# A change to a kernel

A Trainium2 kernel in Tile. Each change is traced through the code before it is run; then its result is given, and at the end why.

## The inputs

From the reference program:

~~~python
D_MODEL = 1024
BATCH = 1
SEQ = 512
DEPTH = 2
N_MIXERS = 2
N_LAYERS_A = (DEPTH + 1) // 2
N_LAYERS_B = DEPTH // 2
EPS = 1e-6
N_MOD = 6
MLA_HEADS = 16
Q_LORA = 512
KV_LORA = 256
QK_NOPE = 64
QK_ROPE = 32
V_HEAD = 64
ROPE_THETA = 10000.0
Q_BLOCK = 128
MASK_VALUE = -1e30
GDN_HEADS = 8
GDN_DK = 128
GDN_DV = 128
CONV_K = 4
CHUNK = 64
D_FF = 2816
N_EXPERTS = 8
TOP_K = 2
D_FF_EXPERT = 1408
MLA_IN = Q_LORA + KV_LORA + QK_ROPE
GDN_QKV = 2 * GDN_HEADS * GDN_DK + GDN_HEADS * GDN_DV
GDN_IN = GDN_QKV + GDN_HEADS * GDN_DV + 2 * GDN_HEADS
DEPTH_2 = 1
HEAD_DIM = 64
N_BRANCHES = 4
BRANCH_WIDTH = 256
RWKV_HEADS = 4
RWKV_WIDTH = RWKV_HEADS * HEAD_DIM
RWKV_DECAY_RANK = 64
RWKV_ICL_RANK = 64
RWKV_GATE_RANK = 128
RWKV_DECAY_SCALE = 0.606531
RWKV_LN_EPS = 64e-5
RWKV_COLS = 3 * RWKV_WIDTH + RWKV_DECAY_RANK + RWKV_ICL_RANK + RWKV_GATE_RANK
DIL_PATTERNS = ((128, 1), (512, 4), (2048, 16))
DIL_GROUPS = 3
DIL_HEADS_PER_GROUP = 4
DIL_QKV = DIL_HEADS * HEAD_DIM
def setup_inputs(seed=0):
    out = dict(first_inputs(seed))
    for name, value in second_inputs(seed + 1).items():
        if name != "x":
            out[name + "_2"] = value
    return out
def setup_inputs(seed=0):
    import zlib
    import numpy as np
    out = dict(_drawn_inputs(seed))
    spreads = {}
    factors = {'mla_q_norm': 6.69}
    for name, (base, spread) in spreads.items():
        noise = np.random.default_rng([zlib.crc32(name.encode()), seed]).standard_normal(out[name].shape)
        drawn = base * np.exp(spread * noise) if base else spread * noise
        out[name] = __import__('jax').numpy.asarray(drawn.astype(out[name].dtype))
    for name, factor in factors.items():
        out[name] = (out[name] * factor).astype(out[name].dtype)
    return out
~~~

## The kernel

This version passes the check below. Parts that the changes do not touch are left out, as marked.

~~~python
import math
from contextlib import ExitStack, contextmanager
import numpy as np
import concourse.bass as bass
import concourse.tile as tile
from concourse import mybir
F32 = mybir.dt.float32
F32R = mybir.dt.float32r
BF16 = mybir.dt.bfloat16
I32 = mybir.dt.int32
U8 = mybir.dt.uint8
U32 = mybir.dt.uint32
AF = mybir.ActivationFunctionType
ALU = mybir.AluOpType
AX = mybir.AxisListType
PSUM = bass.MemoryType.PSUM
P = 128
D = 1024
S = 512
KT = D // P
EPS = 1e-6
NEG = -1e30
class Rows:
    SPEC = [
# ... lines 25 to 34 left out
def const_table():
# ... lines 36 to 42 left out
    first = d < 16
    t["phase"] = np.where(is_cos, math.pi / 2, np.where(first, math.pi, 0.0)).astype(np.float32)[:, None]
    t["turn"] = np.where(is_cos, 0.25, np.where(first, 0.5, 0.0)).astype(np.float32)[:, None]
    sel = np.zeros((P, P), np.float32)
# ... lines 47 to 59 left out
    t["expert"] = np.broadcast_to(np.arange(8, dtype=np.float32), (P, 8)).copy()
    t["slotbase"] = np.broadcast_to(np.arange(8, dtype=np.float32) * Net.CAP - 1, (P, 8)).copy()
    place = np.zeros((P, 8), np.float32)
    place[:, 0::2] = ii[:, None]
# ... lines 64 to 92 left out
def is_mask(name):
    return name.startswith("lev")
IN_PHASE = ("rel", "rel0", "rel2", "hsel", "upto256", "cmask", "ropesel")
class Net:
    def __init__(self, ctx, tc, a, tslots=12):
        self.ctx, self.tc, self.nc, self.a = ctx, tc, tc.nc, a
        self.cp = ctx.enter_context(tc.tile_pool(name="cp", bufs=1))
        self.wp = ctx.enter_context(tc.tile_pool(name="wp", bufs=2))
        self.tp = ctx.enter_context(tc.tile_pool(name="tp", bufs=tslots))
        self.hp = ctx.enter_context(tc.tile_pool(name="hp", bufs=16))
        self.dp = ctx.enter_context(tc.tile_pool(name="dp", bufs=1, space=bass.MemoryType.DRAM))
        self.sp = ctx.enter_context(tc.tile_pool(name="sp", bufs=4))
        self.psg = ctx.enter_context(tc.tile_pool(name="psg", bufs=4, space=PSUM))
        self.psm = ctx.enter_context(tc.tile_pool(name="psm", bufs=4, space=PSUM))
# ... lines 107 to 110 left out
    def nm(self, s):
        self.n += 1
        return f"{self.stage}_{s}_{self.n}"
    def t(self, dtype=F32, name="t"):
        return self.tp.tile([P, 512], dtype, tag="t", name=self.nm(name))
    @contextmanager
    def phase(self, name, **tags):
        with self.tc.tile_pool(name=name, bufs=1) as pool:
            self.php, self.phb = pool, tags
            yield
            self.php, self.phb = None, {}
    def L(self, tag, dtype=F32, name=None):
        return self.php.tile([P, 512], dtype, tag=tag, bufs=self.phb[tag], name=self.nm(name or tag))
    def H(self, dtype=F32R):
        return self.hp.tile([P, 512], dtype, tag="h", name=self.nm("h"))
    def pg(self):
        return self.psg.tile([P, 512], F32, tag="g", name=self.nm("pg"))
    def pm(self):
        return self.psm.tile([P, 512], F32, tag="m", name=self.nm("pm"))
    def small(self, cols, tag=None, bufs=2, dtype=F32):
        return self.sp.tile([P, cols], dtype, tag=tag or f"s{cols}", bufs=bufs, name=self.nm("s"))
    def once(self, cols, tag, dtype=F32, bufs=1):
        return self.php.tile([P, cols], dtype, tag=tag, bufs=bufs, name=self.nm(tag))
    def p128(self):
        return self.small(P, "p128", 8)
    def setup(self):
# ... lines 137 to 144 left out
        cst = self.cp.tile([P, width], F32, name="cst")
# ... lines 146 to 150 left out
    def setup_rest(self):
# ... lines 152 to 156 left out
        masks = self.cp.tile([P, off - m0], U8, name="masks")
# ... lines 158 to 165 left out
        self.identr = self.cp.tile([P, P], F32R, name="identr")
        nc.vector.tensor_copy(self.identr, self.ident)
        hs = self.phase_const("hsel", self.t(name="hsel"))
        self.hselr = self.cp.tile([P, 256], F32R, name="hselr")
        nc.vector.tensor_copy(self.hselr, hs)
    def vectors(self, g, queue):
        nc = self.nc
        spec = Rows.SPEC[g]
        rows = sum(n for _, n in spec)
# ... lines 175 to 181 left out
        vt = self.cp.tile([P, rows], F32, name=f"vec{g}")
# ... lines 183 to 187 left out
    def phase_const(self, name, dst):
        o, w = self.coff[name]
        self.nc.scalar.dma_start(dst[:, :w], self.a["cst"][:, o:o + w])
        return dst[:, :w]
# ... lines 192 to 210 left out
    def load_x(self, x):
        nc = self.nc
        self.x = [self.cp.tile([P, S], F32, name=f"x{k}") for k in range(KT)]
# ... lines 214 to 225 left out
    def store_x(self, out):
        nc = self.nc
        for half in range(2):
            for b in range(4):
                ps = self.pg()
                for k in range(4):
                    nc.tensor.transpose(ps[:, k * P:(k + 1) * P],
                                        self.x[half * 4 + k][:, b * P:(b + 1) * P], self.ident)
                o = self.t(name="xout")
                (nc.vector.tensor_copy if half and b % 2 else nc.scalar.copy)(o, ps)
                nc.sync.dma_start(out[0, b * P:(b + 1) * P, half * 512:(half + 1) * 512], o)
# ... lines 237 to 249 left out
    def split_new(self, src, bias=None, tag="h"):
        if tag == "h":
            hi, lo = self.H(), self.H()
        else:
            hi, lo = self.L(tag, F32R), self.L(tag, F32R)
        self.split(src, hi, lo, bias)
        return hi, lo
    def wraw(self, nk, nco):
        own = self.phb.get("raw", 0)
        self.nraw += 1
        if self.nraw % (own + 2) < own:
            r = self.php.tile([P, nk * nco], F32, tag="raw", bufs=own, name=self.nm("raw"))
        else:
            r = self.wp.tile([P, nk * nco], F32, tag="raw", bufs=2, name=self.nm("raw"))
        return r.rearrange("p (k c) -> p k c", k=nk)
    def wpair(self, nk, nco):
        own = self.phb.get("w", 0)
        self.npair += 1
        pool, bufs = (self.php, own) if self.npair % (own + 2) < own else (self.wp, 2)
        h = pool.tile([P, nk * nco], F32R, tag="wh", bufs=bufs, name=self.nm("wh"))
        l = pool.tile([P, nk * nco], F32R, tag="wl", bufs=bufs, name=self.nm("wl"))
        return h.rearrange("p (k c) -> p k c", k=nk), l.rearrange("p (k c) -> p k c", k=nk)
    def load_w(self, src):
        raw = self.wraw(src.shape[0] // P, src.shape[1])
        self.wq.dma_start(raw, src.rearrange("(k p) c -> p k c", p=P))
        return raw
    def split_w(self, src, engine=None):
        wh, wl = self.wpair(src.shape[1], src.shape[2])
        self.split(src, wh, wl, engine=engine)
        return wh, wl
    def mm3(self, ps, lh, ll, rh, rl, start, stop):
        mm = self.nc.tensor.matmul
        mm(ps, lh, rh, start=start, stop=False)
        mm(ps, lh, rl, start=False, stop=False)
        mm(ps, ll, rh, start=False, stop=stop)
    @staticmethod
    def kcuts(nk):
        cuts, k0, parts = [], 0, -(-nk // 8)
        for i in range(parts):
            n = -(-(nk - k0) // (parts - i))
            cuts.append((k0, n))
            k0 += n
        return cuts
    def unit(self, src, c0):
        cw = min(256, src.shape[1] - c0)
        return cw, [(k0, self.load_w(src[k0 * P:(k0 + n) * P, c0:c0 + cw]))
                    for k0, n in self.kcuts(src.shape[0] // P)]
    def warm(self, src, raw=None):
        cw, raws = (src.shape[1], [(0, raw)]) if raw is not None else self.unit(src, 0)
        own, self.phb["w"] = self.phb.get("w", 0), 0
        self.warmed = cw, raws, [self.split_w(raw[:, :, m:m + P]) for m in range(0, cw, P) for _, raw in raws]
        self.phb["w"] = own
# ... lines 302 to 319 left out
    def sumsq_begin(self):
        return []
    def sumsq_add(self, st, src, engine=None):
        nc = self.nc
        sq = self.t(name="sq" if st else "acc")
        nc.scalar.activation(sq, src, AF.Square)
        if len(st) == 2:
            (engine or nc.vector).tensor_tensor(st[0], st[0], st[1], ALU.add)
            st.pop()
        st.append(sq)
    def rsqrt_small(self, src, scale, eps, n, tag, bufs=2):
# ... lines 331 to 342 left out
    def rstd_cols(self, st, n, eps=EPS):
        nc = self.nc
        ps = self.pm()
        for b in range(4):
            for i, sq in enumerate(st):
                nc.tensor.matmul(ps[:, b * P:(b + 1) * P], sq[:, b * P:(b + 1) * P], self.ones,
                                 start=(i == 0), stop=(i == len(st) - 1))
        return self.rsqrt_small(ps.rearrange("p (b c) -> p b c", b=4)[:, :, 0], 1.0 / n, eps, 4, "rs")
    def rstd_bc(self, st, n, eps=EPS):
        r = self.rstd_cols(st, n, eps)
        return self.bcast_cols(r), r
    def bcast_cols(self, r):
        nc = self.nc
        dg, rb = self.t(name="diag"), self.pm()
        for b in range(4):
            c = slice(b * P, (b + 1) * P)
            nc.vector.tensor_scalar(dg[:, c], self.ident, r[:, b:b + 1], None, ALU.mult)
            nc.tensor.matmul(rb[:, c], self.ones, dg[:, c], start=True, stop=True)
        return rb
    def norm_split(self, tiles, st, n, gain, bias=None, eps=EPS, tag="h", rb=None):
        nc = self.nc
        if rb is None:
            rb, _ = self.rstd_bc(st, n, eps)
        out = []
        for k, x in enumerate(tiles):
            h = self.t(name="hf")
            nc.vector.scalar_tensor_tensor(h, x, gain[:, k:k + 1], rb, ALU.mult, ALU.mult)
            out.append(self.split_new(h, None if bias is None else bias[:, k:k + 1], tag))
        return out
    def cond(self):
        nc = self.nc
        self.sc = self.cp.tile([P, 8], F32, name="silu_c")
        nc.scalar.activation(self.sc, self.v["c"], AF.Silu)
        self.mod = [self.cp.tile([P, 48], F32, name=f"mod{l}") for l in range(2)]
        self.gain = [[self.cp.tile([P, 8], F32, name=f"gain{l}{i}") for i in range(2)] for l in range(2)]
    def ada(self, l, part, share=False):
        nc = self.nc
        acc = []
        def step(k):
# ... lines 382 to 384 left out
            for j in range(2):
                for q in range(2):
                    r = raw[:, j, q * 512:(q + 1) * 512]
                    c = self.sc[:, k + j:k + j + 1]
                    if k + j == 0:
                        acc.append(self.pm() if share and q else
                                   self.wp.tile([P, 512], F32, tag="ada", bufs=2, name=self.nm("ada")))
# ... lines 392 to 416 left out
    def adas(self, l, parts):
        return [f for p in parts for f in self.ada(l, p)]
    def run(self, steps):
        for f in steps:
            f()
    def later(self, steps):
        self.background += steps
    def step(self):
        if self.background:
            self.background.pop(0)()
    def drain(self):
        while self.background:
            self.step()
    def shift(self, l, i):
        return self.mod[l][:, 24 * i:24 * i + 8]
    def gate(self, l, i):
        return self.mod[l][:, 24 * i + 16:24 * i + 24]
    def x_stats(self):
        st = self.sumsq_begin()
        for k in range(KT):
            self.sumsq_add(st, self.x[k])
        return st
    def residual(self, gate, st):
        nc = self.nc
        def evac(m, ps):
            nc.vector.scalar_tensor_tensor(self.x[m], ps, gate[:, m:m + 1], self.x[m], ALU.mult, ALU.add)
            if st is not None:
                self.sumsq_add(st, self.x[m])
        return evac
    def rope_tables(self):
# ... lines 447 to 460 left out
        for c in (c1, c2, c3):
            nc.vector.scalar_tensor_tensor(ang, n, -c, ang, ALU.mult, ALU.add)
        nc.vector.tensor_scalar(ang, ang, self.k["phase"], None, ALU.add)
        nc.vector.tensor_scalar(ang, ang, -3.1415925, 3.1415925, ALU.max, ALU.min)
        tab = self.L("c")
# ... lines 466 to 473 left out
    def add_max(self, out, ps, bias, mx):
        self.nc.vector.tensor_tensor_reduce(out, ps, bias, 1.0, -3e38, ALU.add, ALU.max, mx)
    def mla(self, h):
# ... lines 477 to 483 left out
        def keep(st, base):
            def evac(m, ps):
                x = self.L("lat")
                nc.scalar.activation(x, ps, AF.Copy)
                self.sumsq_add(st, x)
                lat[base + m] = x
            return evac
        def split_cuts(wh, wl, raw, cuts):
            for d_, s_, n in cuts:
                self.split(raw[:, :, s_:s_ + n], wh[:, :, d_:d_ + n], wl[:, :, d_:d_ + n])
        st_kv = self.sumsq_begin()
        self.gemm(w_in[:, 512:768], h, keep(st_kv, 4))
        raw = self.load_w(w_in[:, 768:800])
# ... lines 497 to 545 left out
        def softmax(hd, wh, wl):
# ... lines 547 to 555 left out
            for i in range(4):
                N = (i + 1) * P
# ... lines 558 to 584 left out
        held = None
# ... lines 586 to 604 left out
            def ev_g(m, ps):
                g = gt[m] = self.t(name="silu")
                if rstd is None:
                    nc.scalar.activation(g, ps, AF.Silu)
                    return
                t = self.t(name="gate")
                nc.vector.tensor_tensor(t, ps, rstd, ALU.mult)
                nc.scalar.activation(g, t, AF.Silu)
                nc.gpsimd.tensor_tensor(g, g, rstd, ALU.mult)
            def ev_u(m, ps):
                t = self.t(name="gu")
                nc.vector.tensor_tensor(t, gt[m], ps, ALU.mult)
                act.append(self.split_new(t, tag="act"))
# ... lines 618 to 620 left out
    def mla_block(self, rb):
        self.stage = "norm1"
        self.warm(self.a["mla_w_in"][0][:, 512:768])
        h = self.norm_split(self.x, None, D, self.gain[0][0], self.shift(0, 0), rb=rb)
        self.later(self.adas(0, range(2, 5)))
        with self.phase("mla", k=18, v=8, lat=10, c=5):
            oT = self.mla(h)
            self.stage = "mlaout"
            st = self.sumsq_begin()
            self.gemm(self.a["mla_w_out"][0], oT, self.residual(self.gate(0, 0), st))
        return st
    def ffn1(self, st):
# ... lines 633 to 639 left out
        F = 2816
        with self.phase("ffn1", act=36):
            self.stage = "ffn1"
            self.later([self.diff_constants])
# ... lines 644 to 650 left out
    def split_rows(self, src, n):
        hi, lo = self.t(F32R, "rh"), self.t(F32R, "rl")
        self.split(src, hi[:n], lo[:n])
        return hi, lo
    def bcast_row(self, rows, k, n):
        ps = self.pm()
        pick = self.identr[:n, k:k + 1].broadcast_to([n, P])
        self.nc.tensor.matmul(ps, pick, rows[0][:n, :], start=True, stop=False)
        self.nc.tensor.matmul(ps, pick, rows[1][:n, :], start=False, stop=True)
        return ps
    def rows_to_cols(self, src, n):
        nc = self.nc
        t, ps = self.t(name="rows"), self.pm()
        nc.vector.tensor_copy(t[:n], src)
        for b in range(4):
            nc.tensor.transpose(ps[:, b * n:(b + 1) * n], t[:n, b * P:(b + 1) * P], self.ident[:n, :n])
        return ps[:, :4 * n]
    def cols_to_rows(self, src, n):
        ps = self.pm()
        for b in range(4):
            self.nc.tensor.transpose(ps[:n, b * P:(b + 1) * P], src[:, b * n:(b + 1) * n], self.ident)
        return self.split_rows(ps[:n], n)
    def rsqrt_rows(self, src, n, scale, eps):
        return self.cols_to_rows(self.rsqrt_small(self.rows_to_cols(src, n), scale, eps, 4 * n, f"rq{n}"), n)
# ... lines 675 to 679 left out
        def v3(t):
            return t.rearrange("p (c i) -> p c i", c=4)
        def put(dst, src, mask):
            m = self.k[mask].unsqueeze(1).broadcast_to([P, 4, P])
            nc.vector.copy_predicated(v3(dst), m, v3(src))
# ... lines 685 to 728 left out
    def gdn(self, h):
        nc, a = self.nc, self.a
        mm = nc.tensor.matmul
        H = 8
        w_in = a["gdn_w_in"][0]
        cw = self.v["gdn_conv_w"]
        Q, K, V = {}, {}, {}
# ... lines 736 to 778 left out
            def sm(name):
                return self.once(32, name)
            def v8(t):
                return t.rearrange("p (c f) -> p c f", c=4)
            def rep(t):
                return t.unsqueeze(1).broadcast_to([P, 4, 8])
# ... lines 785 to 823 left out
        def project(g):
            sums = self.pm()
            self.gemm(w_in[:, g * 512:(g + 1) * 512], h, evac(Q, g * 4, sums, 0))
            if g == 0:
                of_token.extend(decay())
            self.gemm(w_in[:, 1024 + g * 512:1024 + (g + 1) * 512], h, evac(K, 8 + g * 4, sums, 4))
            rows = self.rsqrt_rows(sums[:8, :], 8, 1.0, EPS)
            self.gemm(w_in[:, 2048 + g * 512:2048 + (g + 1) * 512], h, evac(V, 16 + g * 4))
            return rows
        def core(g, rrow):
            beta, nbeta, gc, neg, ksc, egl, gcr = of_token
            heads = range(g * 4, g * 4 + 4)
            XT, AT, KS, NT = {}, {}, {}, {}
# ... lines 837 to 923 left out
        def ev_z(m, ps):
            zs[m] = self.L("A")
            nc.scalar.activation(zs[m], ps, AF.Silu)
# ... lines 927 to 935 left out
    def split_rows_psum(self, ps, n):
        r = self.t(name="rows")
        self.nc.vector.tensor_copy(r[:n], ps[:n])
        return self.split_rows(r[:n], n)
    def gdn_block(self, st):
# ... lines 941 to 944 left out
        self.later(self.adas(1, (5,)))
        with self.phase("gdn", A=24, B=12):
            self.moe_tables()
            y = self.gdn(h)
# ... lines 949 to 953 left out
            def ev(m, ps):
                res(m, ps)
                if m:
                    product(m - 1)
# ... lines 958 to 960 left out
    CAP = 3 * P
    NOVER = 2
    NSLOT = 8 * CAP + NOVER * P
    def router_begin(self):
# ... lines 965 to 968 left out
        def per_k(t):
            return t.unsqueeze(2).broadcast_to([P, KT, 8])
# ... lines 971 to 977 left out
        self.rbias = self.cp.tile([P, 8], F32, name="rbias")
        nc.vector.tensor_copy(self.rbias, ps[:, :8])
        acc = self.pm()
        def product(k):
            nc.tensor.matmul(acc[:8, :], w3[:, k, :], self.x[k], start=(k == 0), stop=(k == KT - 1))
        return acc, product
    def route(self, logits, rstd):
# ... lines 985 to 991 left out
        def sm(name, cols=32, dtype=F32):
            return self.once(cols, "ro" + name, dtype)
        def v8(t):
            return t.rearrange("p (c f) -> p c f", c=4)
        def over_tokens(t):
            return t.unsqueeze(1).broadcast_to([P, 4, 8])
# ... lines 998 to 1019 left out
        mm(ps2[:, :8], self.ones, tot, start=True, stop=True)
        mine = sm("mine")
        nc.vector.tensor_tensor(mine, sel, ps[:, :32], ALU.mult)
        cnt, nov, cum, tmp = sm("cnt", 8), sm("nov", 8), sm("cum", 8), sm("tmp", 8)
        nc.vector.tensor_copy(cnt, ps2[:, :8])
        yield mine
        cnti = sm("cnti", 8, I32)
        nc.vector.tensor_copy(cnti, cnt)
        yield cnti
        cap = self.CAP
        nc.vector.tensor_scalar(nov, cnt, cap + 0.5, None, ALU.is_ge)
        nc.vector.tensor_copy(cum, nov)
        for d in (1, 2, 4):
            nc.vector.tensor_copy(tmp, cum)
            nc.vector.tensor_tensor(cum[:, d:], cum[:, d:], tmp[:, :8 - d], ALU.add)
        items = sm("items", 8)
        for i in range(self.NOVER):
            nc.vector.tensor_scalar(tmp, cum, float(i), None, ALU.is_le)
            nc.vector.tensor_reduce(items[:, i:i + 1], tmp, AX.X, ALU.add)
        nc.vector.tensor_copy(items[:, 7:8], cum[:, 7:8])
        nc.vector.memset(items[:, self.NOVER:7], 0.0)
        itemi = sm("itemi", 8, I32)
        nc.vector.tensor_scalar(itemi, items, 7.0, None, ALU.min)
        nc.vector.tensor_tensor(tmp, cum, nov, ALU.subtract)
        nc.vector.tensor_scalar(tmp, tmp, float(P), 7.0 * cap - 1, ALU.mult, ALU.add)
        nc.vector.tensor_tensor(tmp, tmp, self.k["slotbase"], ALU.subtract)
        over, sl = sm("over"), sm("sl")
        nc.vector.tensor_scalar(over, mine, cap + 0.5, None, ALU.is_ge)
        nc.vector.tensor_tensor(v8(over), v8(over), over_tokens(tmp), ALU.mult)
        nc.vector.tensor_tensor(sl, over, mine, ALU.add)
        nc.vector.tensor_tensor(v8(sl), v8(sl), over_tokens(self.k["slotbase"]), ALU.add)
        slots, slotf = [sm("slot0", 4, I32), sm("slot1", 4, I32)], []
        for j in range(2):
            nc.vector.tensor_tensor(oh[j], oh[j], sl, ALU.mult)
            f = sm(f"slotf{j}", 4)
            nc.vector.tensor_reduce(f, v8(oh[j]), AX.X, ALU.add)
            nc.vector.tensor_copy(slots[j], f)
            slotf.append(f)
        wt = [sm("w0", 4), sm("w1", 4)]
        nc.vector.tensor_tensor(wt[1], v8(mx)[:, :, 1], v8(mx)[:, :, 0], ALU.subtract)
        nc.scalar.activation(wt[1], wt[1], AF.Exp)
        den = sm("den", 4)
        nc.vector.tensor_scalar(den, wt[1], 1.0, None, ALU.add)
        nc.vector.reciprocal(wt[0], den)
        nc.vector.tensor_tensor(wt[1], wt[1], wt[0], ALU.mult)
        yield slots, slotf, wt, itemi
    def token_lists(self, picks, n):
        nc = self.nc
        ps = self.pm()
        for b, marks in enumerate(picks):
            for i, (m, c) in enumerate(marks):
                nc.tensor.matmul(ps[:, 2 * b:2 * b + 2], m, self.placeb[:, 2 * c:2 * c + 2], start=(i == 0),
                                 stop=(i == len(marks) - 1))
        v = ps[:, :2 * n].rearrange("p (b o) -> p b o", o=2)
        f, g, idx = self.small(n, "tl0"), self.small(n, "tl1"), self.once(n, f"tl{n}", I32, 8 if n > 1 else 10)
        nc.vector.tensor_copy(f, v[:, :, 0])
        nc.vector.scalar_tensor_tensor(g, v[:, :, 1], float(P), f, ALU.mult, ALU.add)
        nc.vector.tensor_copy(idx, g)
        return idx
    def expert_list(self, mine, e):
        marks = []
        for c in range(4):
            m = self.t(BF16, "mark")[:, :2 * P]
            self.nc.vector.tensor_scalar(m, self.upto, mine[:, c * 8 + e:c * 8 + e + 1], None, ALU.is_equal)
            marks.append(m)
        return self.token_lists([[(m[:, h * P:(h + 1) * P], c) for c, m in enumerate(marks)] for h in range(2)], 2)
    def marks_from(self, m, first, slots):
        self.nc.vector.tensor_scalar(m, self.upto[:, :P], float(first - 1), slots, ALU.add, ALU.is_equal)
    def third_list(self, mine, e):
        t, marks = self.t(BF16, "mark"), []
        for c in range(4):
            m = t[:, c * P:(c + 1) * P]
            self.marks_from(m, 2 * P + 1, mine[:, c * 8 + e:c * 8 + e + 1])
            marks.append((m, c))
        return self.token_lists([marks], 1)
    def overflow_list(self, slotf, i):
        marks = []
        for j in range(2):
            t = self.t(BF16, "mark")
            for c in range(4):
                m = t[:, c * P:(c + 1) * P]
                self.marks_from(m, 8 * self.CAP + i * P, slotf[j][:, c:c + 1])
                marks.append((m, c))
        return self.token_lists([marks], 1)
    def rows_of(self, dram, idx, dst):
        self.nc.gpsimd.indirect_dma_start(
            out=dst, out_offset=None, in_=dram, in_offset=bass.IndirectOffsetOnAxis(ap=idx, axis=0))
    def big(self, name):
        return self.php.tile([P, D], F32, tag="row", bufs=self.phb["row"], name=self.nm(name))
    def transposed_split(self, src, n, own):
        ps = self.pm()
        for k in range(n):
            self.nc.tensor.transpose(ps[:, k * P:(k + 1) * P], src[:, k * P:(k + 1) * P], self.ident)
        hi, lo = (self.L("ah", F32R), self.L("ah", F32R)) if own else (self.H(), self.H())
        self.split(ps[:, :n * P], hi[:, :n * P], lo[:, :n * P])
        return [(hi[:, k * P:(k + 1) * P], lo[:, k * P:(k + 1) * P]) for k in range(n)]
    def gemm_rows(self, pss, acts, src, head=None):
        nk, w = len(acts[0]), src.shape[1]
        mm = self.nc.tensor.matmul
        for k0 in range(0, nk, 4):
            n = min(4, nk - k0)
            raw = head if head is not None and k0 == 0 else self.load_w(src[k0 * P:(k0 + n) * P, :])
            for q in range(0, n, 2):
                m = min(2, n - q)
                wh, wl = self.split_w(raw[:, q:q + m, :], P)
                for ps, act in zip(pss, acts):
                    for k in range(m):
                        xh, xl = act[k0 + q + k]
                        first, last = k0 + q + k == 0, k0 + q + k == nk - 1
                        mm(ps, xh, wh[:, k], start=first, stop=False)
                        mm(ps, xh, wl[:, k], start=False, stop=False)
                        mm(ps, xl, wh[:, k], start=False, stop=last)
    def gather_block(self, idx):
        xg = self.big("xg")
        self.rows_of(self.hrow, idx, xg)
        return xg
    def head(self, src):
        k = src.shape[0] // P
        raw = self.php.tile([P, k * src.shape[1]], F32, tag="head", bufs=2, name=self.nm("head"))
        raw = raw.rearrange("p (k c) -> p k c", k=k)
        self.nc.sync.dma_start(raw, src.rearrange("(k p) c -> p k c", p=P))
        return raw
    def expert_blocks(self, base, rows, wgu, wd, head=None, last=False):
        nc = self.nc
        queue = nc.scalar if last else nc.gpsimd
        F = 1408
        xs = [self.transposed_split(r[:, :512], 4, False) + self.transposed_split(r[:, 512:], 4, False) for r in rows]
        acts = [[] for _ in rows]
        for c0, w in ((0, 512), (512, 512), (1024, 384)):
            pg = [self.pg() for _ in rows]
            self.gemm_rows([p[:, :w] for p in pg], xs, wgu[:, c0:c0 + w], head if c0 == 0 else None)
            ss = []
            for p in pg:
                s_ = self.t(name="silu")
                nc.scalar.activation(s_[:, :w], p[:, :w], AF.Silu)
                ss.append(s_)
            pu = [self.pg() for _ in rows]
            self.gemm_rows([p[:, :w] for p in pu], xs, wgu[:, F + c0:F + c0 + w])
            for i, (act, p, s_) in enumerate(zip(acts, pu, ss)):
                g = self.t(name="gu")
                nc.vector.tensor_tensor(g[:, :w], s_[:, :w], p[:, :w], ALU.mult)
                act += self.transposed_split(g, w // P, i < 2)
        for n in range(2):
            py = [self.pg() for _ in rows]
            self.gemm_rows(py, acts, wd[:, n * 512:(n + 1) * 512])
            for i, p in enumerate(py):
                y = self.t(name="y")
                nc.scalar.activation(y, p, AF.Copy)
                queue.dma_start(self.yrow[base + i * P:base + (i + 1) * P, n * 512:(n + 1) * 512], y)
    def moe_tables(self):
        nc = self.nc
        self.hrow = self.dp.tile([S, D], F32, name="hrow")
        self.yrow = self.dp.tile([self.NSLOT, D], F32, name="yrow")
        z = self.once(512, "zero")
        nc.vector.memset(z, 0.0)
        def fill(i):
            for half in range(2):
                nc.sync.dma_start(self.yrow[i * P:(i + 1) * P, half * 512:(half + 1) * 512], z)
        self.later([lambda i=i: fill(i) for i in range(self.NSLOT // P) if i >= 24 or i % 3])
    def moe_block(self, st, next_w):
        nc, a = self.nc, self.a
        self.stage = "norm4"
        rb, rstd = self.rstd_bc(st, D)
        wgu, wd = a["moe_w_gate_up"][0], a["moe_w_down"][0]
        with self.phase("moe", row=5, ah=12, raw=1, w=1):
            self.upto = self.phase_const("upto256", self.once(256, "upto"))
            self.placeb = self.once(8, "placeb", BF16)
            nc.vector.tensor_copy(self.placeb, self.k["place"])
            self.stage = "route"
            route = self.route(self.logits, rstd)
            mine = next(route)
            lists = [self.expert_list(mine, 0)]
            self.stage = "norm4"
            h = []
            for k in range(KT):
                t = self.H(F32)
                nc.vector.scalar_tensor_tensor(t, self.x[k], self.gain[1][1][:, k:k + 1], rb, ALU.mult, ALU.mult)
                nc.scalar.activation(t, t, AF.Identity, bias=self.shift(1, 1)[:, k:k + 1])
                h.append(t)
            for c in range(4):
                for half in range(2):
                    ps = self.pg()
                    for k in range(4):
                        nc.tensor.transpose(ps[:, k * P:(k + 1) * P], h[half * 4 + k][:, c * P:(c + 1) * P], self.ident)
                    r = self.t(name="hrow")
                    (nc.scalar.copy if half else nc.vector.tensor_copy)(r, ps)
                    nc.sync.dma_start(self.hrow[c * P:(c + 1) * P, half * 512:(half + 1) * 512], r)
            self.stage = "route"
            def pair(idx):
                return [self.gather_block(idx[:, b:b + 1]) for b in range(2)]
            rows = pair(lists[0])
            lists += [self.expert_list(mine, e) for e in range(1, 8)]
            counts = next(route)
            self.stage = "moe"
            why = "worked out within this range"
            head = self.head(wgu[0, 0:4 * P, 0:512])
            for e in range(8):
                head, this = self.head(wgu[e + 1, 0:4 * P, 0:512] if e < 7 else next_w), head
                nxt = pair(lists[e + 1]) if e < 7 else None
                n = nc.values_load(counts[0:1, e:e + 1], min_val=0, max_val=S, skip_runtime_bounds_check_because=why)
                with self.tc.If(n > 2 * P) as three:
                    third = self.gather_block(self.third_list(mine, e))
                    self.expert_blocks(e * self.CAP, rows + [third], wgu[e], wd[e], this, e == 7)
                with three.Else():
                    with self.tc.If(n > P) as two:
                        self.expert_blocks(e * self.CAP, rows, wgu[e], wd[e], this, e == 7)
                    with two.Else():
                        self.expert_blocks(e * self.CAP, rows[:1], wgu[e], wd[e], this, e == 7)
                rows = nxt
                if e == 1:
                    slots, slotf, wt, items = next(route)
            self.stage = "moeover"
            nov = nc.values_load(items[0:1, 7:8], min_val=0, max_val=self.NOVER, skip_runtime_bounds_check_because=why)
            def overflow(i):
                with self.tc.If(nov > i):
                    row = self.gather_block(self.overflow_list(slotf, i))
                    e = nc.values_load(items[0:1, i:i + 1], engines=[mybir.EngineType.SP], min_val=0, max_val=7,
                                       skip_runtime_bounds_check_because=why)
                    self.expert_blocks(8 * self.CAP + i * P, [row], wgu[bass.ds(e, 1)].rearrange("o k c -> (o k) c"),
                                       wd[bass.ds(e, 1)].rearrange("o k c -> (o k) c"), last=True)
                    if i + 1 < self.NOVER:
                        overflow(i + 1)
            overflow(0)
            self.stage = "moecomb"
            acc = []
            for c in range(4):
                y = [self.big("y0"), self.big("y1")]
                for j in range(2):
                    self.rows_of(self.yrow, slots[j][:, c:c + 1], y[j])
                nc.scalar.activation(y[0], y[0], AF.Copy, scale=wt[0][:, c:c + 1])
                o = [self.t(name="mo") for _ in range(2)]
                for half in range(2):
                    b = slice(half * 512, (half + 1) * 512)
                    nc.vector.scalar_tensor_tensor(o[half], y[1][:, b], wt[1][:, c:c + 1], y[0][:, b],
                                                   ALU.mult, ALU.add)
                acc.append(o)
            self.warm(next_w, head)
            two = self.small(16, "two", 1)
            w2 = two.rearrange("p (k j) -> p k j", j=2)
            nc.vector.memset(w2[:, :, 0], 1.0)
            nc.vector.tensor_tensor(w2[:, :, 1], self.v["final_norm"], self.v["final_norm"], ALU.mult)
            sums = self.pm()
            ev = self.residual(self.gate(1, 1), None)
            def columns(k):
                ps = self.pm() if 4 <= k < 7 else self.pg()
                for c in range(4):
                    nc.tensor.transpose(ps[:, c * P:(c + 1) * P], acc[c][k // 4][:, (k % 4) * P:(k % 4 + 1) * P],
                                        self.ident)
                return ps
            cols = [columns(k) for k in range(KT - 1)]
            for k in range(KT):
                ev(k, cols[k] if k < KT - 1 else columns(k))
                sq = self.t(name="sq")
                nc.scalar.activation(sq, self.x[k], AF.Square)
                nc.tensor.matmul(sums[:2, :], w2[:, k], sq, start=(k == 0), stop=(k == KT - 1))
        return sums
    def gemm_tokens(self, src, h, order, dst):
        raw = self.load_w(src)
        ps = [self.pg() for _ in range(4)]
        mm = self.nc.tensor.matmul
        for half in range(2):
            wh, wl = self.split_w(raw[:, half * 4:(half + 1) * 4, :])
            for b in range(4):
                for q in range(4):
                    k = half * 4 + q
                    xh, xl = order(h[k][0], b), order(h[k][1], b)
                    p = ps[b][:, :256]
                    mm(p, xh, wh[:, q], start=(k == 0), stop=False)
                    mm(p, xh, wl[:, q], start=False, stop=False)
                    mm(p, xl, wh[:, q], start=False, stop=(k == 7))
        for b in range(4):
            dst(b, ps[b][:, :256])
    def head_rows(self, ps, pair, sq, first, last):
        w = self.k["hrow"]
        self.nc.tensor.matmul(ps[:4, :], w[:, 2:6] if pair == 0 else w[:, 0:4], sq, start=first, stop=last)
    def bcast_heads(self, rows, pair):
        ps = self.pm()
        pick = self.hselr[:4, pair * P:(pair + 1) * P]
        self.nc.tensor.matmul(ps, pick, rows[0][:4, :], start=True, stop=False)
        self.nc.tensor.matmul(ps, pick, rows[1][:4, :], start=False, stop=True)
        return ps
    def rwkv(self, h):
        nc, a = self.nc, self.a
        mm = nc.tensor.matmul
        w_in = a["w_in_2"][0]
        v_ = self.v
        blk = [slice(c * P, (c + 1) * P) for c in range(4)]
        DS = 0.606531
        def c3(t):
            return t.rearrange("p (c i) -> p c i", c=4)
        omu = self.once(8, "omu")
        nc.vector.tensor_scalar(omu, v_["rwkv_mu"], -1.0, 1.0, ALU.mult, ALU.add)
        oka = self.once(2, "oka")
        nc.vector.tensor_scalar(oka, v_["rwkv_k_a"], -1.0, 1.0, ALU.mult, ALU.add)
        upg, w0t = self.L("W"), self.L("W")
        up, gup, w0b = upg[:, 0:256], upg[:, 256:512], w0t[:, 0:256]
        nc.scalar.dma_start(up[0:64, :], a["rwkv_w_up_2"][0])
        nc.scalar.dma_start(up[64:128, :], a["rwkv_a_up_2"][0])
        nc.scalar.dma_start(gup, a["rwkv_g_up_2"][0])
        nc.scalar.dma_start(w0b, a["rwkv_w0_2"][0:1, :].broadcast_to([P, 256]))
        px = {}
        def evac(base):
            def ev(j, ps):
                m = base + j
                y = self.L("W")
                nc.scalar.activation(y, ps, AF.Copy, scale=omu[:, m:m + 1])
                nc.vector.scalar_tensor_tensor(y[:, 1:], ps[:, :S - 1], v_["rwkv_mu"][:, m:m + 1], y[:, 1:],
                                               ALU.mult, ALU.add)
                px[m] = y
            return ev
        self.gemm(w_in[:, 768:1024], h, evac(6))
        self.wq = nc.sync
        self.gemm(w_in[:, 0:768], h, evac(0))
        yield
        zwa, zg = px[6], px[7]
        nc.scalar.activation(zwa[0:64, :], zwa[0:64, :], AF.Tanh)
        nc.scalar.activation(zg, zg, AF.Sigmoid)
        sg = [self.L("W") for _ in range(2)]
        for c, b in enumerate(blk):
            ps = self.pm()
            mm(ps[:, :256], zwa[0:64, b], up[0:64, :], start=True, stop=True)
            t = self.t(name="zw")
            nc.vector.tensor_tensor(t[:, :256], ps[:, :256], w0b, ALU.add)
            for pr in range(2):
                nc.scalar.activation(sg[pr][:, b], t[:, pr * P:(pr + 1) * P], AF.Sigmoid)
        av, kk, ss = [], [], self.pm()
        for pr in range(2):
            ps = self.pm()
            mm(ps, up[64:128, pr * P:(pr + 1) * P], zwa[64:128, :], start=True, stop=True)
            t = self.L("W")
            nc.scalar.activation(t, ps, AF.Sigmoid, bias=v_["rwkv_a0"][:, pr:pr + 1])
            av.append(t)
            t = self.L("W")
            nc.vector.tensor_scalar(t, px[2 + pr], v_["rwkv_k_k"][:, pr:pr + 1], None, ALU.mult)
            kk.append(t)
            sq = self.t(name="sq")
            nc.scalar.activation(sq, t, AF.Square)
            self.head_rows(ss, pr, sq, pr == 0, pr == 1)
        rn = self.small(16, "rn")
        nc.scalar.activation(rn, self.rows_to_cols(ss[:4, :], 4), AF.Sqrt)
        nc.vector.tensor_scalar(rn, rn, 1e-12, None, ALU.max)
        rr = self.small(16, "rr")
        nc.vector.reciprocal(rr, rn)
        kkr = self.cols_to_rows(rr, 4)
        bonus, od = [], []
        for pr in range(2):
            r, k, vT = px[pr], px[2 + pr], px[4 + pr]
            rb = self.bcast_heads(kkr, pr)
            nc.vector.tensor_tensor(kk[pr], kk[pr], rb, ALU.mult)
            t = self.t(name="ka")
            nc.vector.tensor_scalar(t, av[pr], v_["rwkv_k_a"][:, pr:pr + 1], oka[:, pr:pr + 1], ALU.mult, ALU.add)
            nc.vector.tensor_tensor(k, k, t, ALU.mult)
            nc.vector.tensor_tensor(av[pr], av[pr], kk[pr], ALU.mult)
            bT = av[pr]
            w2 = self.p128()
            nc.vector.tensor_scalar(w2, self.k["bones"], v_["rwkv_r_k"][:, pr:pr + 1], None, ALU.mult)
            t = self.t(name="rk")
            nc.vector.tensor_tensor(t, r, k, ALU.mult)
            ps = self.pm()
            mm(ps, w2, t, start=True, stop=True)
            bo = self.L("W")
            nc.vector.tensor_tensor(bo, ps, vT, ALU.mult)
            bonus.append(bo)
            ps = self.pm()
            for b in blk:
                nc.tensor.transpose(ps[:, b], vT[:, b], self.ident)
            V = self.L("W")
# ... lines 1387 to 1404 left out
            A = self.L("W")
# ... lines 1406 to 1427 left out
                def masked(lhs, rhs, mask, tag):
                    ps = self.pm()
                    for b in blk:
                        mm(ps[:, b], lhs[rs, b], rhs[rs, b], start=True, stop=True)
                    d = self.L("W") if tag else self.t(name="Mab")
                    nc.gpsimd.memset(d, 0.0)
                    nc.vector.copy_predicated(c3(d), self.k[mask].unsqueeze(1).broadcast_to([P, 4, P]), c3(ps))
                    return d
# ... lines 1436 to 1443 left out
            for c, b in enumerate(blk):
# ... lines 1445 to 1453 left out
                U = self.p128()
# ... lines 1455 to 1458 left out
                SA = self.p128()
# ... lines 1460 to 1487 left out
        rows = self.rsqrt_rows(ss[:4, :], 4, 1.0 / 64, 64e-5)
# ... lines 1489 to 1504 left out
        def ev_b(m, ps):
            t = self.L("m")
            nc.scalar.activation(t, ps, AF.Sigmoid)
            sgb.append(t)
        def ev_a(m, ps):
            nc.vector.tensor_tensor(sgb[m], sgb[m], ps, ALU.mult)
# ... lines 1511 to 1548 left out
    def diff_constants(self):
        nc, a = self.nc, self.a
        lam = self.cp.tile([P, 4], F32, name="lam")
# ... lines 1552 to 1562 left out
        gn = self.cp.tile([P, 1], F32, name="subg")
# ... lines 1564 to 1567 left out
    def diff(self, h):
# ... lines 1569 to 1573 left out
        Q, K, V = [], [], [self.L("W") for _ in range(2)]
        def ev(dst, scale):
            def f(m, ps):
                t = self.L("W")
                nc.scalar.activation(t, ps, AF.Copy, scale=scale)
                dst.append(t)
            return f
# ... lines 1581 to 1583 left out
        def vdst(b, ps):
            nc.scalar.activation(V[b // 2][:, (b % 2) * 256:(b % 2 + 1) * 256], ps, AF.Copy)
        self.gemm_tokens(w_in[:, b0 + 512:b0 + 768], h, lambda t, b: t[:, b * P:(b + 1) * P], vdst)
        O, po = [], {}
        def softmax(hd):
# ... lines 1589 to 1592 left out
            for i in range(4):
                N = (i + 1) * P
# ... lines 1595 to 1632 left out
        held = None
# ... lines 1634 to 1644 left out
        rows = self.rsqrt_rows(ss[:4, :], 4, 1.0 / 64, 1e-5)
# ... lines 1646 to 1651 left out
    def dilated(self, h):
# ... lines 1653 to 1661 left out
        O = {}
        mcol = [self.once(16, f"dm{g}") for g in range(3)]
        scol = [self.once(16, f"ds{g}") for g in range(3)]
        def c4(t):
            return t.rearrange("p (c i) -> p c i", c=4)
        for g in range(3):
            dil = (1, 4, 16)[g]
            def perm(t):
                return t if g == 0 else t.rearrange("p (l r) -> p r l", r=4)
            def straight(t):
                return t if g == 0 else t.rearrange("p (r l) -> p r l", r=4)
            Q, K, V = [], [], [self.L("W") for _ in range(2)]
            def ev(dst, scale):
                def f(m, ps):
                    t = self.L("W")
                    nc.scalar.activation(straight(t), perm(ps), AF.Copy, scale=scale)
                    dst.append(t)
                return f
# ... lines 1680 to 1682 left out
            def order(t, b):
                return t[:, b * P:(b + 1) * P] if g == 0 else t.rearrange("p (l r) -> p r l", r=4)[:, b, :]
            def vdst(b, ps):
                nc.scalar.activation(V[b // 2][:, (b % 2) * 256:(b % 2 + 1) * 256], ps, AF.Copy)
# ... lines 1687 to 1748 left out
                    def vb(j):
                        return V[j // 2][:, (j % 2) * 256 + hd * 64:(j % 2) * 256 + hd * 64 + 64]
# ... lines 1751 to 1758 left out
        def rows(col, g):
            ps = self.pm()
            for b in range(4):
                lhs = col[:, b * 4:(b + 1) * 4]
                if g == 0:
                    dst = ps[:4, b * P:(b + 1) * P]
                else:
                    dst = ps[:4, :].rearrange("p (l r) -> p r l", r=4)[:, b, :]
                mm(dst, lhs, self.ident, start=True, stop=True)
            t = self.L("W")
            nc.vector.tensor_copy(t[:4], ps[:4])
            return t
        m = [rows(mcol[g], g) for g in range(3)]
        s_ = [rows(scol[g], g) for g in range(3)]
        M = self.t(name="M")
# ... lines 1774 to 1797 left out
            def ev_g(m, ps):
                t = self.L("g")
                j = n * 8 + q * 2 + m
                nc.scalar.activation(t, ps, AF.Tanh, scale=0.5, bias=self.half_bias[:, j:j + 1])
                g[m] = t
            def ev_b(m, ps):
                k = q * 2 + m
                if first:
                    self.merged[k] = self.L("m")
                    nc.vector.scalar_tensor_tensor(self.merged[k], g[m], 1.0, ps, ALU.add, ALU.mult)
                else:
                    nc.vector.scalar_tensor_tensor(g[m], g[m], 1.0, ps, ALU.add, ALU.mult)
                    nc.vector.tensor_tensor(self.merged[k], self.merged[k], g[m], ALU.add)
# ... lines 1811 to 1813 left out
    def post(self, ys, st_y, gain):
        nc = self.nc
        rb, _ = self.rstd_bc(st_y, D)
        for k in range(KT):
            nc.vector.scalar_tensor_tensor(ys[k], ys[k], gain[:, k:k + 1], rb, ALU.mult, ALU.mult)
            (nc.gpsimd if k % 2 else nc.vector).tensor_tensor(self.x[k], self.x[k], ys[k], ALU.add)
# ... lines 1820 to 1871 left out
        def ev(m, ps):
            t = self.L("m")
            nc.scalar.activation(t, ps, AF.Copy)
            ys.append(t)
            self.sumsq_add(st_y, t)
# ... lines 1877 to 1895 left out
    def ffn2(self, h, st):
        nc, a = self.nc, self.a
        F = 2816
        with self.phase("ffn2", act=32, f=8):
            rstd = self.once(512, "rstd")
            ps, _ = self.rstd_bc(st, D)
# ... lines 1902 to 1908 left out
                def ev(m, ps):
                    if half == 0:
                        ys[m] = self.L("f")
                        nc.scalar.activation(ys[m], ps, AF.Copy)
                    else:
                        nc.vector.tensor_tensor(ys[m], ys[m], ps, ALU.add)
                        self.sumsq_add(st_y, ys[m])
# ... lines 1916 to 1918 left out
    def forward(self, out):
        self.setup()
        self.load_x(self.a["x"])
        self.cond()
        with self.phase("start", raw=6):
            self.run(self.ada(0, 1, True) + self.ada(0, 0, True))
        rb, _ = self.rstd_bc(self.x_stats(), D)
# ... lines 1926 to 1930 left out
        self.stage = "norm5"
        with self.phase("mix2", W=23, y=8, m=8, g=2):
            h, st = self.mix_residual(*self.mix2(self.norm_twice(st)))
        self.ffn2(h, st)
        self.stage = "store"
        self.store_x(out)
_INS = [
# ... lines 1938 to 1946 left out
def kernel(**inputs):
# ... lines 1948 to 1951 left out
    for name in _INS:
        a = np.ascontiguousarray(inputs[name])
        arrays[f"in_{name}_dram"] = a
        args[name] = nc.dram_tensor(f"in_{name}_dram", a.shape, mybir.dt.from_np(a.dtype), kind="ExternalInput").ap()
    table = np.ascontiguousarray(np.concatenate(list(const_table().values()), axis=1))
    arrays["in_cst_dram"] = table
    args["cst"] = nc.dram_tensor("in_cst_dram", table.shape, F32, kind="ExternalInput").ap()
    out = nc.dram_tensor("out_0_dram", (1, S, D), F32, kind="ExternalOutput").ap()
    with tile.TileContext(nc) as tc:
        with ExitStack() as ctx:
            Net(ctx, tc, args).forward(out)
    r = run_bass_kernel_spmd(nc, [arrays], core_ids=[0])
    return r.results[0]["out_0_dram"]
~~~

## The check

Each version is built for the chip and then run in the instruction-level simulator with its race detector on. The run must end, and the outputs must be finite and agree with the reference within bounds. A version can fail by a data race, a semaphore race, a deadlock, NaN or inf, wrong values, a read of memory that it has not written, or a refusal by the build. The simulator fills memory that was never written with NaN and refuses most reads of bytes that still belong to an earlier tile. Tile gives a tile its slot at its first write; tiles of one tag take their slots in the order in which the code first writes them, while other ready work may be reordered; a deadlock over slots is found when the kernel is built.

## Change 1, to the kernel above

~~~diff
--- before.py
+++ after.py
@@ -1205,9 +1205,7 @@
                     (nc.scalar.copy if half else nc.vector.tensor_copy)(r, ps)
                     nc.sync.dma_start(self.hrow[c * P:(c + 1) * P, half * 512:(half + 1) * 512], r)
             self.stage = "route"
-            def pair(idx):
-                return [self.gather_block(idx[:, b:b + 1]) for b in range(2)]
-            rows = pair(lists[0])
+            row = self.gather_block(lists[0][:, 0:1])
             lists += [self.expert_list(mine, e) for e in range(1, 8)]
             counts = next(route)
             self.stage = "moe"
@@ -1215,17 +1213,18 @@
             head = self.head(wgu[0, 0:4 * P, 0:512])
             for e in range(8):
                 head, this = self.head(wgu[e + 1, 0:4 * P, 0:512] if e < 7 else next_w), head
-                nxt = pair(lists[e + 1]) if e < 7 else None
+                nxt = self.gather_block(lists[e + 1][:, 0:1]) if e < 7 else None
                 n = nc.values_load(counts[0:1, e:e + 1], min_val=0, max_val=S, skip_runtime_bounds_check_because=why)
                 with self.tc.If(n > 2 * P) as three:
-                    third = self.gather_block(self.third_list(mine, e))
-                    self.expert_blocks(e * self.CAP, rows + [third], wgu[e], wd[e], this, e == 7)
+                    more = [self.gather_block(lists[e][:, 1:2]), self.gather_block(self.third_list(mine, e))]
+                    self.expert_blocks(e * self.CAP, [row] + more, wgu[e], wd[e], this, e == 7)
                 with three.Else():
                     with self.tc.If(n > P) as two:
-                        self.expert_blocks(e * self.CAP, rows, wgu[e], wd[e], this, e == 7)
+                        more = [self.gather_block(lists[e][:, 1:2])]
+                        self.expert_blocks(e * self.CAP, [row] + more, wgu[e], wd[e], this, e == 7)
                     with two.Else():
-                        self.expert_blocks(e * self.CAP, rows[:1], wgu[e], wd[e], this, e == 7)
-                rows = nxt
+                        self.expert_blocks(e * self.CAP, [row], wgu[e], wd[e], this, e == 7)
+                row = nxt
                 if e == 1:
                     slots, slotf, wt, items = next(route)
             self.stage = "moeover"
~~~

### Trace

1. Hunk one drops `pair` and `rows = pair(lists[0])`. It adds `row = self.gather_block(lists[0][:, 0:1])`, so one tile of tag "row" (`php`, `bufs=5`) is gathered instead of two. Hunk two: `nxt` becomes one gather of column 0 of `lists[e + 1]`. The `n > 2 * P` branch gathers column 1 of `lists[e]` and then the third list. The `n > P` branch gathers column 1. The last branch passes `[row]`, and `row = nxt` replaces `rows = nxt`. Touched: tag "row", reads of the "tl2" tiles, reads of DRAM `hrow`, and GpSimd DMAs inside branches.

2. Names. Is a removed name still used? `pair` and `rows` have no other reader in the printed `moe_block`; `self.rows_of` is a method. The new name `row` also occurs in `overflow`, as `row = self.gather_block(self.overflow_list(slotf, i))`. That assignment makes it local to `overflow`, and each nested call has its own. After e=7 the outer `row` is `None`, and nothing after the loop reads it. Inside the loop, the last use at e=7 is `[row]` before `row = nxt`, and it holds the tile gathered at e=6.

3. Which rows reach which block? `expert_blocks` stores block i at `self.yrow[base + i * P:...]`. With n > 256 the list is [column 0, column 1, third], the same order as `rows + [third]`. With 128 < n <= 256 it is [column 0, column 1], as before. With n <= 128 it is [column 0], equal to the old `rows[:1]`. By hand: e=0 uses `row` from `lists[0]` and `nxt` from `lists[1]`; e=3 uses `row` gathered at e=2 from `lists[3]` and `more` from `lists[3]`; e=7 uses `lists[7]`. The second index is `e`, not `e + 1`, which agrees with the tile that `row` holds.

4. Are the index bytes still live when read later? Column 1 is now read inside the If of trip e, where the earlier code read it one trip before. `token_lists` makes `idx` with `self.once(n, f"tl{n}", I32, 8 if n > 1 else 10)`. Eight `expert_list` calls (e = 0..7) take eight "tl2" tiles from eight slots, so no ninth tile reuses one. Both columns are written by one `nc.vector.tensor_copy(idx, g)` before either read. `third_list` uses "tl1" with 10 slots: 8 thirds and up to 2 overflow lists. No index tile is overwritten in the loop.

5. Index values. With n > 128, column 1 holds the tokens of ranks 129 to 256. A position with no match in any mark sums to 0 in the matmul group, giving index 0, a valid row of the 512-row `hrow`. Column 1 is not used at all when n <= 128. So there is no out-of-bounds gather, and spare rows hold row 0's data exactly as before.

6. `hrow` as source. Its writers are `nc.sync.dma_start(self.hrow[c * P:(c + 1) * P, ...], r)`, eight of them, before the first gather in the code. The Trainium skill states that two DMAs are not ordered by engine or queue and that a dependent DMA needs a wait on the first one's completion semaphore. `hrow` is a `dp` tile, so the read-after-write dependency is tracked and Tile emits that wait. The new gathers come later still, and nothing rewrites `hrow` in the loop. Does the gather race with the `yrow` stores? They are separate DRAM tiles, so no bytes are shared.

7. Slots of "row", 5 per phase. Before trip 0: row(0) takes one. Trip 0: `nxt` takes a second. The three-branch takes two more, which makes 4. The two-branch takes one. Even if tiles of both branches counted as held until the whole If ends, the sum is row + nxt + 2 + 1 = 5, which equals `bufs`. Trip 1 needs one slot for row(2): row(0) was last read by transposes inside the If of trip 0, so its release precedes. Trip 4 is the same: row(4), row(5), then 2 and 1. At e=7 `nxt` is `None`, so the peak is 4. A slot is therefore available at every first write.

8. Can the order of first writes bring a cycle? Tag order is row(e+1), column 1, third, column 1 of the other branch, row(e+2). The `nxt` gather is written in code before the If that reads row(e), and it needs only a slot whose last reader belongs to trip e-1 or earlier. The new branch gathers need slots whose holders are neither row(e) nor row(e+1). The If is a discrete unit, so row(e+2) cannot jump into it and take a slot. No instruction waits on a later one.

9. Engine issue in the branches. The gather runs on `nc.gpsimd`, in front of the y stores that use `nc.gpsimd` when `last` is false. The stores depend on transposes of the gathered rows, and the gather is earlier, so the queue order agrees with the dependency. At e=7 stores go to `nc.scalar`, so the two-branch gains a GpSimd DMA where its printed lines had none on that queue. Does GpSimd follow that branch? `nc.values_load(counts[0:1, e:e + 1], ...)` names no engine subset, unlike the SP-only load in `overflow`. Differing DMA counts between branches already arise, with 6, 4 and 2 y stores, and Tile emits all the semaphores for these joins.

10. The gathered tile before the PE reads it. `transposed_split(r[:, :512], 4, False)` reads both halves of `[P, 1024]`, and the gather fills all 128 partitions of 1024 columns. The dependency lies inside one branch, between a DMA and TensorE, and Tile puts the wait there. Overwriting a slot formerly read by transposes of an earlier trip is a write-after-read, covered by the release. `rows_of` takes a `[P, 1]` index in both forms, so operand legality is unaltered. The DMA lands in SBUF, not PSUM.

11. PSUM and other tags. `third_list` calls `self.pm()` once and frees it after its copies. It now follows one extra gather, which uses no PSUM. "head", "ah", "h" and "t" counts per branch are unaltered, because the number of blocks per branch is. SBUF space is unaltered, since `row=5` stays.

12. After the loop. `overflow` takes one "row" tile per level, at most two, and the combine takes `y0` and `y1` for four c, with five slots. No expert tile remains held then. `yrow` blocks not written by a branch keep the fill from `moe_tables`, whose conditions match blocks 1 and 2 of each expert, and block 0 is always written.

13. Weighing. No fault was met. The riskiest new access is the column-1 gather inside the branches, which reads an index tile longer after its writing and takes a slot in two sibling branches. It is closed by the 8 slots of "tl2" in `token_lists` and by `row=5` against a worst sum of 5. `route`, `split` and `load_w`'s queue choice are partly unseen, but the diff leaves them alone. The forecast is that the version passes, with gathers of unused second blocks avoided and some latency moved into the branches.

Verdict before the run: it passes the check (chance of passing: 92 in 100).

### Result

The version passed the check.

## Why change 1 passed

A near version deadlocked:

~~~text
DeadlockException: Deadlock detected!
Tile moe_head_2441_11775 (needed by I-11776, InstDMACopy from kernel.py::1140) is waiting for a slot of tag 'head' of pool 'moe' (bufs=2); all of that tag's slots are held by moe_head_1977_9408, moe_head_1978_9410.
Tile moe_xg_1980_9424 (needed by I-9423, BassTileConditionalBlock from kernel.py::1218) is waiting for a slot of tag 'row' of pool 'moe' (bufs=4); only 2 of that tag's slots are held (by moe_xg_1979_9412, route_xg_1919_9241), but this control-flow block can't start until as many are free as its body uses.
If the tiles on a line above must be live at the same time, raise bufs= for their tag or give some of them another tag.
[cut]
~~~

From that version to this one:

~~~diff
--- before.py
+++ after.py
@@ -1182,5 +1182,5 @@
         rb, rstd = self.rstd_bc(st, D)
         wgu, wd = a["moe_w_gate_up"][0], a["moe_w_down"][0]
-        with self.phase("moe", row=4, ah=12, raw=1, w=1):
+        with self.phase("moe", row=5, ah=12, raw=1, w=1):
             self.upto = self.phase_const("upto256", self.once(256, "upto"))
             self.placeb = self.once(8, "placeb", BF16)
~~~

The likeliest break was slots of tag `row`. The change moves gathers into the branches. At trip 0, `row` and `nxt` are live when the If is reached. Its body first writes two tiles in `more = [self.gather_block(lists[e][:, 1:2]), self.gather_block(self.third_list(mine, e))]` and one in the `n > P` branch: three, though only one branch runs.

The rule comes from the message: a control-flow block "can't start until as many are free as its body uses". With `row=4`, two slots were held by `moe_xg_1979_9412` and `route_xg_1919_9241`, leaving two free. The build refused, so the body's need exceeds two; three is the count from the code, with both sibling branches added. The larger branch alone would need two, and would have fitted.

`with self.phase("moe", row=5, ah=12, raw=1, w=1):` leaves exactly three free, so each block starts. The `head` line is likely a consequence: the third head needs a slot whose reader sits inside the blocked If.

The late reads of column 1 are safe because `token_lists` gives tag `tl2` eight slots for eight experts. The `hrow` tile is written before all gathers, and Tile orders those accesses.

On a chip. No chip run of this version is shown, and a pass in the simulator leaves that open.

The trace in hindsight. The forecast was right. Step 7 decided it: it counted `row`, `nxt`, two gathers and one gather, "the sum is row + nxt + 2 + 1 = 5, which equals `bufs`". It put this as "Even if tiles of both branches counted"; the near version's refusal with two free slots shows that they do count together. The result settles the doubts of steps 7 and 8 about slots. Step 5's reading of column 1 as ranks 129 to 256 rested on parts of `const_table` and `route` that are left out; the pass bears it out for the simulator.

To carry over. When gathers move into If and Else bodies while the next trip's tile of that tag is held across them, add up the tiles of the tag over all sibling branches, plus those live on entry, and compare that sum with the tag's `bufs`.
